# Spreading the factor sums of u over groups 0 to 3, with prefetched loads, a new step order in weave and one PSUM tile per out_half block

A Trainium2 kernel in Tile, reviewed for correctness before it was run.

## The reference

~~~python
import jax, jax.numpy as jnp
from jax import lax
import numpy as np
D_MODEL = 1024
BATCH = 1
SEQ = 512
DEPTH = 1
N_META = 16
POOL_WIDTH = D_MODEL
POOL_GROUPS = 4
POOL_GROUP_DIM = POOL_WIDTH // POOL_GROUPS
POOL_WINDOWS = (2, 4, 8, 16)
SSM_EXPAND = 2
D_INNER = SSM_EXPAND * D_MODEL
SSM_HEAD_DIM = 64
SSM_HEADS = D_INNER // SSM_HEAD_DIM
SSM_GROUPS = 8
HEADS_PER_GROUP = SSM_HEADS // SSM_GROUPS
D_STATE = 128
CONV_WIDTH = 4
CHUNK = 128
D_XBC = D_INNER + 2 * SSM_GROUPS * D_STATE
D_FF = 4 * D_MODEL
N_BRANCHES = 2
EPS = 1e-5
OFF_POOL = 0
OFF_Z = OFF_POOL + POOL_WIDTH
OFF_XBC = OFF_Z + D_INNER
OFF_DT = OFF_XBC + D_XBC
OFF_GATE = OFF_DT + SSM_HEADS
IN_COLS = OFF_GATE + N_BRANCHES * D_MODEL
kernel_name = "hybrid_pool_ssd_gated_parallel"
def rmsnorm(x, w):
    xf = x.astype(jnp.float32)
    xf = xf * lax.rsqrt(jnp.mean(xf * xf, axis=-1, keepdims=True) + EPS)
    return xf.astype(x.dtype) * w
def pool_mixer(u, w_group, scale):
    bsz, seqlen, _ = u.shape
    ug = u.reshape(bsz, seqlen, POOL_GROUPS, POOL_GROUP_DIM)
    pos = jnp.arange(seqlen)[None, :, None]
    outs = []
    for g, win in enumerate(POOL_WINDOWS):
        xg = ug[:, :, g, :]
        cs = jnp.cumsum(xg.astype(jnp.float32), axis=1)
        shifted = jnp.pad(cs, ((0, 0), (win, 0), (0, 0)))[:, :seqlen]
        count = jnp.minimum(pos + 1, win).astype(jnp.float32)
        mean = (cs - shifted) / count
        outs.append(mean.astype(u.dtype) - xg)
    pooled = jnp.stack(outs, axis=2)
    y = jnp.einsum("blgc,gcd->blgd", pooled, w_group).reshape(bsz, seqlen, POOL_WIDTH)
    return y * scale
def causal_depthwise_conv(x, w, b):
    seqlen = x.shape[1]
    xp = jnp.pad(x, ((0, 0), (CONV_WIDTH - 1, 0), (0, 0)))
    y = b
    for k in range(CONV_WIDTH):
        y = y + xp[:, k:k + seqlen] * w[k]
    return y
def ssd_chunked(x, dt, a, b_mat, c_mat):
    bsz, seqlen = x.shape[0], x.shape[1]
    pad = (-N_META) % CHUNK
    lp = seqlen + pad
    nc = lp // CHUNK
    def fpad(t):
        return jnp.pad(t, [(0, 0), (pad, 0)] + [(0, 0)] * (t.ndim - 2))
    xf = fpad(x).astype(jnp.float32)
    dtf = fpad(dt).astype(jnp.float32)
    bf = fpad(b_mat).astype(jnp.float32).reshape(bsz, nc, CHUNK, SSM_GROUPS, D_STATE)
    cf = fpad(c_mat).astype(jnp.float32).reshape(bsz, nc, CHUNK, SSM_GROUPS, D_STATE)
    xdt = (xf * dtf[..., None]).reshape(bsz, nc, CHUNK, SSM_GROUPS, HEADS_PER_GROUP, SSM_HEAD_DIM)
    a_dt = (dtf * a.astype(jnp.float32)).reshape(bsz, nc, CHUNK, SSM_GROUPS, HEADS_PER_GROUP)
    a_cs = jnp.cumsum(a_dt, axis=2)
    mask = jnp.tril(jnp.ones((CHUNK, CHUNK), dtype=bool))[:, :, None, None]
    diff = a_cs[:, :, :, None] - a_cs[:, :, None, :]
    lmat = jnp.exp(jnp.where(mask, diff, -jnp.inf))
    cb = jnp.einsum("bclgn,bcsgn->bclsg", cf, bf)
    y_diag = jnp.einsum("bclsg,bclsgr,bcsgrp->bclgrp", cb, lmat, xdt)
    decay_states = jnp.exp(a_cs[:, :, -1:] - a_cs)
    states = jnp.einsum("bclgn,bclgr,bclgrp->bcgrpn", bf, decay_states, xdt)
    chunk_decay = jnp.exp(a_cs[:, :, -1])
    def step(h, inp):
        dec, st = inp
        return dec[..., None, None] * h + st, h
    h0 = jnp.zeros((bsz, SSM_GROUPS, HEADS_PER_GROUP, SSM_HEAD_DIM, D_STATE), jnp.float32)
    _, prev = lax.scan(step, h0, (jnp.moveaxis(chunk_decay, 1, 0), jnp.moveaxis(states, 1, 0)))
    prev = jnp.moveaxis(prev, 0, 1)
    y_off = jnp.einsum("bclgn,bcgrpn,bclgr->bclgrp", cf, prev, jnp.exp(a_cs))
    y = (y_diag + y_off).reshape(bsz, lp, SSM_HEADS, SSM_HEAD_DIM)[:, pad:]
    return y.astype(x.dtype)
def mamba2_branch(z, xbc, dt_raw, conv_w, conv_b, dt_bias, a_log, d_skip, norm_w):
    bsz, seqlen, _ = z.shape
    xbc = jax.nn.silu(causal_depthwise_conv(xbc, conv_w, conv_b))
    xs = xbc[..., :D_INNER].reshape(bsz, seqlen, SSM_HEADS, SSM_HEAD_DIM)
    b_mat = xbc[..., D_INNER:D_INNER + SSM_GROUPS * D_STATE].reshape(bsz, seqlen, SSM_GROUPS, D_STATE)
    c_mat = xbc[..., D_INNER + SSM_GROUPS * D_STATE:].reshape(bsz, seqlen, SSM_GROUPS, D_STATE)
    dt = jax.nn.softplus(dt_raw + dt_bias)
    a = -jnp.exp(a_log)
    y = ssd_chunked(xs, dt, a, b_mat, c_mat) + xs * d_skip[:, None]
    y = y.reshape(bsz, seqlen, D_INNER) * jax.nn.silu(z)
    yg = y.reshape(bsz, seqlen, SSM_GROUPS, D_INNER // SSM_GROUPS).astype(jnp.float32)
    yg = yg * lax.rsqrt(jnp.mean(yg * yg, axis=-1, keepdims=True) + EPS)
    return yg.reshape(bsz, seqlen, D_INNER).astype(z.dtype) * norm_w
def setup_inputs(seed: int = 0) -> dict:
    key = jax.random.key(seed)
    ks = jax.random.split(key, 24)
    f32 = jnp.float32
    nrm = lambda k, shape, s: jax.random.normal(k, shape, f32) * s
    dt_init = jnp.exp(jax.random.uniform(ks[9], (DEPTH, SSM_HEADS), f32, np.log(1e-3), np.log(1e-1)))
    return {
        "x": nrm(ks[0], (BATCH, SEQ, D_MODEL), 1.0),
        "meta_tokens": nrm(ks[1], (N_META, D_MODEL), 1.0),
        "mix_norm_w": 1.0 + nrm(ks[2], (DEPTH, D_MODEL), 0.02),
        "w_in": nrm(ks[3], (DEPTH, D_MODEL, IN_COLS), D_MODEL ** -0.5),
        "b_gate": nrm(ks[4], (DEPTH, N_BRANCHES * D_MODEL), 0.02),
        "pool_w_group": nrm(ks[5], (DEPTH, POOL_GROUPS, POOL_GROUP_DIM, POOL_GROUP_DIM), POOL_GROUP_DIM ** -0.5),
        "pool_scale": 1.0 + nrm(ks[6], (DEPTH, POOL_WIDTH), 0.02),
        "w_pool_up": nrm(ks[7], (DEPTH, POOL_WIDTH, D_MODEL), POOL_WIDTH ** -0.5),
        "conv_w": nrm(ks[8], (DEPTH, CONV_WIDTH, D_XBC), CONV_WIDTH ** -0.5),
        "conv_b": nrm(ks[10], (DEPTH, D_XBC), 0.02),
        "dt_bias": dt_init + jnp.log(-jnp.expm1(-dt_init)),
        "a_log": jnp.log(jax.random.uniform(ks[11], (DEPTH, SSM_HEADS), f32, 1.0, 16.0)),
        "d_skip": 1.0 + nrm(ks[12], (DEPTH, SSM_HEADS), 0.02),
        "ssd_norm_w": 1.0 + nrm(ks[13], (DEPTH, D_INNER), 0.02),
        "w_ssd_out": nrm(ks[14], (DEPTH, D_INNER, D_MODEL), D_INNER ** -0.5),
        "w_o": nrm(ks[15], (DEPTH, D_MODEL, D_MODEL), D_MODEL ** -0.5),
        "mlp_norm_w": 1.0 + nrm(ks[16], (DEPTH, D_MODEL), 0.02),
        "w_ff1": nrm(ks[17], (DEPTH, D_MODEL, D_FF), D_MODEL ** -0.5),
        "w_ff2": nrm(ks[18], (DEPTH, D_FF, D_MODEL), 0.5 * D_FF ** -0.5),
        "final_norm_w": 1.0 + nrm(ks[19], (D_MODEL,), 0.02),
    }
def reference(x, meta_tokens, mix_norm_w, w_in, b_gate, pool_w_group, pool_scale, w_pool_up,
              conv_w, conv_b, dt_bias, a_log, d_skip, ssd_norm_w, w_ssd_out, w_o,
              mlp_norm_w, w_ff1, w_ff2, final_norm_w):
    bsz = x.shape[0]
    meta = jnp.broadcast_to(meta_tokens[None].astype(x.dtype), (bsz, N_META, D_MODEL))
    h = jnp.concatenate([meta, x], axis=1)
    for i in range(DEPTH):
        u = rmsnorm(h, mix_norm_w[i])
        proj = u @ w_in[i]
        u_pool = proj[..., OFF_POOL:OFF_Z]
        z = proj[..., OFF_Z:OFF_XBC]
        xbc = proj[..., OFF_XBC:OFF_DT]
        dt_raw = proj[..., OFF_DT:OFF_GATE]
        gates = jax.nn.sigmoid(proj[..., OFF_GATE:] + b_gate[i])
        gate_pool = gates[..., :D_MODEL]
        gate_ssd = gates[..., D_MODEL:]
        y_pool = pool_mixer(u_pool, pool_w_group[i], pool_scale[i]) @ w_pool_up[i]
        y_ssd = mamba2_branch(z, xbc, dt_raw, conv_w[i], conv_b[i], dt_bias[i], a_log[i],
                              d_skip[i], ssd_norm_w[i]) @ w_ssd_out[i]
        h = h + (gate_pool * y_pool + gate_ssd * y_ssd) @ w_o[i]
        v = rmsnorm(h, mlp_norm_w[i])
        hid = jax.nn.relu(v @ w_ff1[i])
        h = h + (hid * hid) @ w_ff2[i]
    out = rmsnorm(h, final_norm_w)
    return out[:, N_META:]
_drawn_inputs = setup_inputs
def setup_inputs(seed=0):
    import zlib
    import numpy as np
    out = dict(_drawn_inputs(seed))
    spreads = {}
    factors = {'mix_norm_w': 3.344,
     'b_gate': 8.0,
     'pool_scale': 6.852,
     'conv_b': 24.968,
     'd_skip': 64.0,
     'ssd_norm_w': 48.392,
     'mlp_norm_w': 16.776,
     'final_norm_w': 8.091}
    for name, (base, spread) in spreads.items():
        noise = np.random.default_rng([zlib.crc32(name.encode()), seed]).standard_normal(out[name].shape)
        drawn = base * np.exp(spread * noise) if base else spread * noise
        out[name] = __import__('jax').numpy.asarray(drawn.astype(out[name].dtype))
    for name, factor in factors.items():
        out[name] = (out[name] * factor).astype(out[name].dtype)
    return out
~~~

## The kernel before

This version passed the check below.

Parts that the change does not touch are left out, as marked.

~~~python
from contextlib import ExitStack, nullcontext
import numpy as np
import concourse.bass as bass
from concourse import mybir
from concourse._compat import with_exitstack
from concourse.masks import make_identity
F32 = mybir.dt.float32
F32R = mybir.dt.float32r
AF = mybir.ActivationFunctionType
ALU = mybir.AluOpType
P = 128
D = 1024
SEQ = 512
NM = 16
L = SEQ + NM
HALF = L // 2
NK = D // P
G = 8
R = 4
HEADS = 32
DI = 2048
FF = 4096
EPS = 1e-5
WIN = (2, 4, 8, 16)
OFF_Z = 1024
OFF_XBC = 3072
OFF_DT = 7168
OFF_GATE = 7200
V_MIX, V_BG, V_PS, V_CW, V_CB, V_DS, V_SN, V_MN, V_DTB, V_AL = (
    0, 8, 24, 32, 160, 192, 208, 224, 232, 233)
V_N = 234
GATES_FIRST = 4
GATE_AT = {1: 4, 2: 5, 3: 6}
POOL_ORDER = (3, 2, 1, 0)
MERGE = (0, 4, 1, 5, 2, 6, 3, 7)
WO_ORDER = [(q, i) for q in ("b11", "b12", "b22") for i in range(2)]
WARM = 9
SUMS_AT = {0: (0,), 1: (1,), 2: (2, 3)}
X_PAIRS = (4, 5, 6, 7)
BC_PAIRS = ()
PAIRS = [(k, g) for g in range(G) for k in "bx" if g in (BC_PAIRS if k == "b" else X_PAIRS)]
SETS_AT = {0: 1, 1: 1, 2: 2, 3: 1, 4: 2, 5: 2, 6: 1, 7: 1}
PIECES = {4: 21, 7: 14}
SETS_POOL = 0
PLAIN = 4
PARTS = ([(d, range(8, 12)) for d in range(2)] + [(d, range(12, 14)) for d in range(2)]
         + [(d, range(8, 14)) for d in range(2, NK)])
@with_exitstack
def kernel_body(ctx: ExitStack, tc, xT, x, w, fx, f1, f2, vec, fnw, out):
    nc = tc.nc
    act, dve, pe, pool = nc.scalar, nc.vector, nc.tensor, nc.gpsimd
    const = ctx.enter_context(tc.tile_pool(name="const", bufs=1, side="left"))
    wp = ctx.enter_context(tc.tile_pool(name="wp", bufs=4, side="left"))
    dram = ctx.enter_context(tc.tile_pool(name="dram", bufs=1, space=bass.MemoryType.DRAM))
    psa = ctx.enter_context(tc.tile_pool(name="psa", bufs=2, space=bass.MemoryType.PSUM))
    psb = ctx.enter_context(tc.tile_pool(name="psb", bufs=4, space=bass.MemoryType.PSUM))
# ... lines 57 to 59 left out
    def raw_tile(name):
        nraw[0] += 1
        if scan_raw and nraw[0] % 4 == 0:
            return scan_raw[0].tile([P, 1024], F32, tag="raw", name=name)
        return wp.tile([P, 1024], F32, tag="raw", name=name, bufs=3)
    def block_tiles():
        b = nblk[0]
        nblk[0] += 1
        return (b, raw_tile(f"raw{b}"),
                wp.tile([P, 1024], F32R, tag="whi", name=f"whi{b}"),
                wp.tile([P, 1024], F32R, tag="wlo", name=f"wlo{b}"))
    def block_load(t, c):
        nc.sync.dma_start(t[1][:, c], w[t[0], :, c])
    def block_part(t, c):
        block_load(t, c)
        block_split(t, c)
    def block_split(t, c, behind=None):
        b, raw, hi, lo = t
        act.copy(hi[:, c], raw[:, c])
        with tc.issue_after(behind.ins) if behind is not None else nullcontext():
            dve.tensor_tensor(lo[:, c], raw[:, c], hi[:, c].bitcast(F32), op=ALU.subtract)
    def block(behind=None):
        t = block_tiles()
        block_load(t, slice(0, 1024))
        block_split(t, slice(0, 1024), behind)
        return t[2:]
    def raw_block():
        b = nblk[0]
        nblk[0] += 1
        t = wp.tile([P, 1024], F32, tag="raw", name=f"raw{b}", bufs=3)
        nc.sync.dma_start(t, w[b])
        return t
    def split_form(src, c, name):
        hi = wp.tile([P, 1024], F32R, tag="whi", name=f"whi{name}")
        lo = wp.tile([P, 1024], F32R, tag="wlo", name=f"wlo{name}")
        act.copy(hi[:, c], src[:, c])
        dve.tensor_tensor(lo[:, c], src[:, c], hi[:, c].bitcast(F32), op=ALU.subtract)
        return hi, lo
    def units():
        while True:
            hi, lo = block()
            for j in range(NK):
                yield hi[:, j * P : (j + 1) * P], lo[:, j * P : (j + 1) * P]
    def mm3s(ps, pairs, first=True, last=True):
        for n, ((ah, al), (bh, bl)) in enumerate(pairs):
            pe.matmul(ps, ah, bh, start=first and n == 0, stop=False)
            pe.matmul(ps, ah, bl, start=False, stop=False)
        for n, ((ah, al), (bh, bl)) in enumerate(pairs):
            pe.matmul(ps, al, bh, start=False, stop=last and n == len(pairs) - 1)
    ident = const.tile([P, P], F32, name="ident")
    make_identity(nc, ident)
    ones_r = const.tile([P, P], F32R, name="ones_r")
    ones_f = const.tile([P, P], F32, name="ones_f")
    dve.memset(ones_f, 1.0)
    dve.tensor_copy(ones_r, ones_f)
    tri = const.tile([P, P], F32, name="tri")
    pool.affine_select(out=tri, in_=ones_f, compare_op=ALU.is_ge, fill=0.0, base=0,
                       pattern=[[1, P]], channel_multiplier=-1)
    eps = const.tile([P, 1], F32, name="eps")
    dve.memset(eps, EPS)
    vs = const.tile([P, V_N], F32, name="vs")
# ... lines 121 to 123 left out
    dtok = const.tile([P, 2, 4, HEADS], F32, name="dtok")
    dtm = const.tile([NM, 2, HEADS], F32, name="dtm")
    dec = const.tile([P, 4, HEADS], F32, name="dec")
    cdec = const.tile([P, 4, HEADS], F32, name="cdec")
    wmeta = const.tile([P, HEADS], F32, name="wmeta")
    seen = const.tile([P, 64], F32, name="seen")[:, :1]
    dve.memset(wmeta, 0.0)
    u_stack = ExitStack()
    up = u_stack.enter_context(tc.tile_pool(name="up", bufs=1, side="left"))
    uh = [up.tile([P, 64 + SEQ], F32R, name=f"uh{k}")[:, 64 - NM :] for k in range(NK)]
    ul = [up.tile([P, 64 + SEQ], F32R, name=f"ul{k}")[:, 64 - NM :] for k in range(NK)]
    gp_stack = ExitStack()
    gtp = gp_stack.enter_context(tc.tile_pool(name="gtp", bufs=2, side="left", reuse_waits="tile"))
    tf_stack = ExitStack()
    tf = tf_stack.enter_context(tc.tile_pool(name="tf", bufs=1, side="left", reuse_waits="tile"))
    T = {(n, p, k): tf.tile([P, L], F32R, name=f"t{n}{p}{k}") for n in "01" for p in "hl" for k in range(4)}
    gc_stack = ExitStack()
    gc = gc_stack.enter_context(tc.tile_pool(name="gc", bufs=2, side="left", reuse_waits="tile"))
    gate_d = [dram.tile([P, SEQ], F32, name=f"gate_d{d}") for d in range(NK)]
    acc_d = [dram.tile([P, SEQ], F32, name=f"acc_d{d}") for d in range(NK)]
    def psum2(name):
        return psa.tile([P, 1024], F32, tag="mm", name=name)
    def psum1(name):
        return psb.tile([P, 512], F32, tag="s", name=name)
# ... lines 148 to 154 left out
    def proj(outs, wblk, rhs):
        for part in range(2):
            for k in range(NK):
                wt = wblk[part][:, k * P : (k + 1) * P]
                for o, c in outs:
                    pe.matmul(o, wt, rhs[0][k][:, c], start=part == 0 and k == 0, stop=part == 1 and k == NK - 1)
                    if part == 0:
                        mm[0] = pe.matmul(o, wt, rhs[1][k][:, c], start=False, stop=False)
# ... lines 163 to 171 left out
    pre = pre_stack.enter_context(tc.tile_pool(name="pre", bufs=1, side="right"))
    xt = [pre.tile([P, L], F32, name=f"xt{k}") for k in range(NK)]
    xh = [pre.tile([P, 64 + SEQ], F32R, name=f"xh{k}")[:, 64 - NM :] for k in range(NK)]
    xl = [pre.tile([P, 64 + SEQ], F32R, name=f"xl{k}")[:, 64 - NM :] for k in range(NK)]
    pre.tile([P, 24], F32, name="x_pad")
    rsb = pre.tile([P, L], F32, name="rsb")
    q = pre.tile([P, L], F32, name="q")
    X, U = (xh, xl), (uh, ul)
    H = HEADS
    HF = (slice(0, HALF), slice(HALF, L))
# ... lines 182 to 186 left out
    wdt = pre.tile([P, NK, H], F32, tag="wdt", name="wdt")
    wB, wC = block_tiles(), block_tiles()
    e32 = pre.tile([P, 2 * H], F32, name="e32")[:, :H]
# ... lines 190 to 221 left out
    def square(k):
        if k == 0:
            act.activation(q, xt[k], AF.Square)
        else:
            s = pre.tile([P, L], F32, tag="sq", name=f"sq{k}", bufs=2)
# ... lines 227 to 242 left out
    dts_ = pre.tile([P, L], F32, tag="raw0", name="dtp", bufs=3)
# ... lines 244 to 251 left out
    def col_sums(name, qt, n2, tags, bufs=1):
        qh = n2.tile(list(qt.shape), F32R, tag=tags[0], name=f"qh{name}", bufs=bufs)
        ql = n2.tile(list(qt.shape), F32R, tag=tags[1], name=f"ql{name}", bufs=bufs)
# ... lines 255 to 257 left out
    NT = L // 6
# ... lines 259 to 261 left out
    rs = pre.tile([NT, 6], F32, name="rs")
    rsh = pre.tile([NT, 6], F32R, name="rsh")
    rsl = pre.tile([NT, 6], F32R, name="rsl")
# ... lines 265 to 269 left out
    for t, name in ((rsh, "dgh"), (rsl, "dgl")):
        d = pre.tile([NT, 6, NT], F32R, tag="sq", name=name, bufs=2)
# ... lines 272 to 282 left out
    dp = dts.enter_context(tc.tile_pool(name="dp", bufs=1, side="right"))
    W = P + NM
    def dtile(name):
        return dp.tile([P, W], F32, name=name)
# ... lines 287 to 293 left out
    ea = dp.tile([P, 1], F32, name="ea")
# ... lines 295 to 309 left out
    acs_d = dram.tile([H, SEQ], F32, name="acs_d")
    for c in range(4):
        nc.gpsimd.dma_start(acs_d[:, c * P : (c + 1) * P], acs[c * H : (c + 1) * H, :P])
    def dt_out():
        sel = pre.tile([P, 2, P], F32, tag="wdt", name="sel")
# ... lines 315 to 333 left out
    u_d = [dram.tile([P, L], F32, name=f"u_d{k}") for k in range(NK)]
# ... lines 335 to 354 left out
    def group_tiles(g):
        xc = gc.tile([P, 2, L], F32, tag="xc", name=f"xc{g}")
        bt = gc.tile([P, L], F32, tag="bt", name=f"bt{g}")
        ct = gc.tile([P, SEQ], F32, tag="ct", name=f"ct{g}")
        zt = gc.tile([P, 2, SEQ], F32, tag="zt", name=f"zt{g}", bufs=1)
        return xc, bt, ct, zt
    def first_raw(name, ps, skip):
        r = pre.tile([P, L - skip], F32, tag="raw0", name=f"raw0_{name}", bufs=3)
# ... lines 363 to 372 left out
    MULTIPLY = (("b11", "A11", 0, True, False), ("b21", "A12", 1, True, True), ("t2", "S2", 0, False, False),
                ("t1", "S1", 1, True, False), ("s3", "S3", 0, False, False), ("b22", "S4", 1, False, True),
                ("t4", "A22", 0, False, True))
    def pair_operands(i):
        s, h = divmod(i, 2)
        q = {"b11": B11, "b22": B22, "b21": B21}
        for a in range(0, 7, 2):
# ... lines 380 to 383 left out
            hi = wp.tile([P, 1024], F32R, tag="whi", name=f"whip{n}")
            lo = wp.tile([P, 1024], F32R, tag="wlo", name=f"wlop{n}")
            for j, m in enumerate(ms):
                src = fx[s, q[m]] if m in q else wsum["fx", s, m]
                nc.sync.dma_start(raw[:, 512 * j : 512 * (j + 1)], src[:, 512 * h : 512 * (h + 1)])
            c = slice(0, 512 * len(ms))
            block_split((n, raw, hi, lo), c)
            for j in range(len(ms)):
                yield hi[:, 512 * j : 512 * (j + 1)], lo[:, 512 * j : 512 * (j + 1)]
    def pair(kind, g, r):
        ps = psum2(f"pq{kind}{g}")
        banks = (ps[:, :HALF], ps[:, 512 : 512 + HALF])
        operands = pair_operands(PAIRS.index((kind, g)))
        one, two = HF
        for m, f, n, start, stop in MULTIPLY:
            o = banks[n]
            wt = next(operands)
            f = factor_u(f)
            for low in range(2):
                for k in range(4):
                    wk = wt[low][:, k * P : (k + 1) * P]
                    pe.matmul(o, wk, f[k][0], start=start and not low and k == 0,
                              stop=stop and low == 1 and k == 3, skip_group_check=True)
                    if not low:
                        pe.matmul(o, wk, f[k][1], start=False, stop=False, skip_group_check=True)
            if m == "b11":
                act.copy(r[0][:, one], o)
            elif m == "b21":
                dve.tensor_tensor(r[0][:, one], r[0][:, one], o, op=ALU.add)
            elif m == "t2":
                act.activation(r[1][:, one], o, AF.Copy, scale=-1.0)
            elif m == "t1":
                act.copy(r[1][:, two], o)
                yield
            elif m == "s3":
                dve.tensor_tensor(r[1][:, two], r[1][:, two], o, op=ALU.subtract)
            elif m == "b22":
                dve.tensor_tensor(r[1][:, one], r[1][:, one], o, op=ALU.add)
            else:
                act.copy(r[0][:, two], o)
    def raw_pair(kind, g):
        return [stg.tile([P, L], F32, tag=t, name=f"{t}{kind}{g}") for t in ("ra", "rb")]
    def group_proj(g, cur, gate=None):
        first = g == 0
        xc, bt, ct, zt = cur
        def plain(dst, t, skip):
            if first and (dst is bt or dst is ct):
                view = viewB if dst is bt else viewC
            else:
                runs, view = wide(psum2(f"px{g}_{t}"), skip)
                proj(runs, block(), X if first else U)
            conv(dst, first_raw(t, view, skip) if first else view, t)
        def z_half(ps, i):
            with tc.issue_after(done[0].ins) if g == 1 else nullcontext():
                wt = block()
            proj(narrow(ps), wt, X if first else U)
        bcs = ((bt, 16 + g, 0), (ct, 24 + g, NM - 4))
        xs = ((xc[:, 0, :], 2 * g, 0), (xc[:, 1, :], 2 * g + 1, 0))
        both = g in BC_PAIRS
        for kind, ts, paired in (("b", bcs, both), ("x", xs, g in X_PAIRS)):
            if paired:
                r = raw_pair(kind, g)
                yield from pair(kind, g, r)
                for (dst, t, skip), src in zip(ts, r):
                    conv(dst, src[:, skip:], t)
                yield
# ... lines 450 to 454 left out
            if both:
                i = 0 if kind == "b" else 1
                ps = psum2(f"pz{g}_{i}")[:, :SEQ]
                z_half(ps, i)
                z_ready[g] = act.activation(zt[:, i, :], ps, AF.Silu)
                yield
        if both:
            return
        if gate is not None:
            gate_pool(gate)
            yield
        ps = psum2(f"pz{g}")
        for i in range(2):
            z_half(ps[:, i * SEQ : (i + 1) * SEQ], i)
        zf = zt.rearrange("p i t -> p (i t)")
        if first:
            dve.tensor_tensor(zt, ps.rearrange("p (i t) -> p i t", i=2),
                              rsb[:, NM:].unsqueeze(1).to_broadcast([P, 2, SEQ]), op=ALU.mult)
            z_ready[g] = act.activation(zf, zf, AF.Silu)
        else:
            z_ready[g] = act.activation(zf, ps, AF.Silu)
        yield
    def bc(ap, n):
        return ap.unsqueeze(len(ap.shape)).to_broadcast(list(ap.shape) + [n])
    def ssd(g, cur):
        xc, bt, ct, zt = cur
# ... lines 481 to 484 left out
        abc = gs.tile([P, R, SEQ], F32, tag="abc", name=f"abc{g}")
        abc_load[g] = nc.gpsimd.dma_start(abc, acs_d[hs, :].partition_broadcast(P))
        xdt = gs.tile([P, 4, R, 64], F32, tag="xdt", name=f"xdt{g}")
        btok = gs.tile([P, 4, P], F32, tag="btok", name=f"btok{g}")
        xddm = gs.tile([P, R, 64], F32, tag="xddm", name=f"xddm{g}")
# ... lines 490 to 508 left out
        xdd = gs.tile([P, 3, R, 64], F32, tag="xdd", name=f"xdd{g}")
        x_decayed[g] = dve.tensor_tensor(xdd, xdt[:, :3, :, :], bc(dec[:, :3, hs], 64), op=ALU.mult)
        eb = gs.tile([P, 2, SEQ], F32, tag="eb", name=f"eb{g}")
        ap = abc.rearrange("p (i j) l -> p i j l", j=2)
        for j in range(2):
            js = slice(64 * j, 64 * j + 64)
            with tc.issue_after((z_ready if g in X_PAIRS[1:] else x_ready)[g].ins):
                act.activation(eb[js, :, :], ap[js, :, j, :], AF.Exp)
        dm = abc.rearrange("p r (c l) -> p r c l", c=4)
        for r in range(R):
# ... lines 519 to 532 left out
        pc = psum1(f"pcb{g}")
        with tc.issue_after(filled[g].ins) if g in X_PAIRS and g in filled else nullcontext():
            for c in range(4):
                pe.matmul(pc[:, c * P : (c + 1) * P], bt[:, tok(c)], ct[:, ctok(c)], start=True, stop=True)
        cbm = gs.tile([P, 4, P], F32, tag="cbm", name=f"cbm{g}")
        dve.tensor_tensor(cbm, pc.rearrange("p (c l) -> p c l", c=4),
                          tri.unsqueeze(1).to_broadcast([P, 4, P]), op=ALU.mult)
        st = [gs.tile([P, R, 64], F32, tag=f"st{c}", name=f"st{c}_{g}") for c in range(4)]
# ... lines 541 to 543 left out
        for c in range(3):
            pe.matmul(pv[c + 1], btok[:, c, :], xdd[:, c, :, :].rearrange("p r d -> p (r d)"),
                      start=True, stop=True)
        y_first[g] = st0 = act.copy(flat(st[0]), pv[0])
        if g == G - 1:
            with tc.issue_after(st0.ins):
                decay()
        for c in range(3):
            dve.tensor_tensor(st[c + 1], st[c], bc(cdec[:, c, hs], 64), op=ALU.mult)
            dve.tensor_tensor(flat(st[c + 1]), flat(st[c + 1]), pv[c + 1], op=ALU.add)
        for rs_ in ((slice(0, 2), slice(2, R)) if g == G - 1 else (slice(0, R),)):
            n = rs_.stop - rs_.start
            masked[g] = dve.tensor_tensor(dm[:, rs_], dm[:, rs_], cbm.unsqueeze(1).to_broadcast([P, n, 4, P]),
                                          op=ALU.mult)
        mark[0] = st[3][:, 0, :1]
        yield
        yt = gs.tile([P, 2, SEQ], F32, tag="yt", name=f"yt{g}")
# ... lines 561 to 579 left out
        sq = gs.tile([P, 2, SEQ], F32, tag="eb", name=f"sqg{g}")
        squared[g] = act.activation(sq, yt, AF.Square)
        dve.tensor_tensor(sq[:, 0, :], sq[:, 0, :], sq[:, 1, :], op=ALU.add)
        qh, ql = col_sums(f"g{g}", sq[:, 0, :], gs, ("btok", "cbm"))
# ... lines 584 to 588 left out
        rs = gs.tile([P, SEQ], F32, tag="cbm", name=f"rs{g}")
# ... lines 590 to 593 left out
        for i in range(2):
            y = yt[:, i, :]
            dve.scalar_tensor_tensor(y, y, col(V_SN, 2 * g + i), rs, op0=ALU.mult, op1=ALU.mult)
            yh = yp.tile([P, SEQ], F32R, tag="yh", name=f"yh{g}_{i}")
            yl = yp.tile([P, SEQ], F32R, tag="yl", name=f"yl{g}_{i}")
            act.copy(yh, y)
            dve.tensor_tensor(yl, y, yh.bitcast(F32), op=ALU.subtract)
            ys.append((yh, yl))
        yield
    done, abc_load, masked, y_first, squared, b_meta, x_decayed = {}, {}, {}, {}, {}, {}, {}
    def weave(a, b, n, sums, side):
        end = object()
        a, sums = [a], [sums]
        while a or b or side:
            for t in [a] + [b] * n:
                for q in (t, sums):
                    if q and next(q[0], end) is end:
                        q.pop(0)
            side = [q for q in side if next(q, end) is not end]
        for q in sums:
            for _ in q:
                pass
    m1 = {}
    def staged(name):
        return gtp.tile([P, SEQ], F32, tag="gt", name=name)
    def gate_pool(d, first=False):
        ps = psum2(f"pgp{d}")[:, :SEQ]
        proj(narrow(ps), block(), X if first else U)
        o = m1[d] if d in m1 else staged(f"gp{d}")
        if first:
            dve.tensor_tensor(o, ps, rsb[:, NM:], op=ALU.mult)
        act.activation(o, o if first else ps, AF.Sigmoid, bias=col(V_BG, d))
        if d not in m1:
            nc.scalar.dma_start(gate_d[d], o)
    sets = [("fx", n) for n in range(fx.shape[0])] + [
            ("f2", 0), ("f2", 1), ("f1", 0), ("f1", 1), ("f1", 2), ("f2", 2), ("f2", 3), ("f1", 3),
            ("f2", 4), ("f1", 4), ("f2", 5), ("f1", 5), ("f2", 6)]
    assert len(sets) == fx.shape[0] + f1.shape[0] + f2.shape[0]
    SUMS = {"fx": ("t1", "s3", "t2", "t4"), "f1": ("t1", "s3", "t2", "t4"), "f2": ("t1", "s3")}
    wsum = {(*t, n): dram.tile([P, 1040], F32, name="{}{}_{}".format(*t, n))[:, :1024]
            for t in sets for n in SUMS[t[0]]}
    def weight_steps():
        t = sets.pop(0)
        src = {"fx": fx, "f1": f1, "f2": f2}[t[0]][t[1]]
        o = {n: wsum[(*t, n)] for n in SUMS[t[0]]}
# ... lines 639 to 649 left out
    def weight_sums():
        for end in weight_steps():
            pass
        return end
    def weight_sums_at(n, pieces):
        total = sum(2 * len(SUMS[t[0]]) for t in sets[:n])
        steps = (e for _ in range(n) for e in weight_steps())
        put = i = 0
        while put < total:
            i += 1
            if put * pieces < i * total:
                at = pool.tensor_copy(seen, mark[0])
                with tc.issue_after(at.ins):
                    next(steps)
                put += 1
            yield
        assert next(steps, None) is None
    cur = group_tiles(0)
    for _ in group_proj(0, cur):
# ... lines 669 to 676 left out
    gs = gc_stack.enter_context(tc.tile_pool(name="gs", bufs=1, side="left", reuse_waits="tile"))
    yp = ctx.enter_context(tc.tile_pool(name="yp", bufs=8, side="right", reuse_waits="tile"))
    st_stack = ExitStack()
    stg = st_stack.enter_context(tc.tile_pool(name="stg", bufs=1, side="right", reuse_waits="tile"))
    scan_raw.append(stg)
    ys = []
    def ssd_out(d, ps, ks):
        wh, wl = block()
        cs = [slice(n * P, (n + 1) * P) for n in range(len(ks))]
        mm3s(ps, [((wh[:, c], wl[:, c]), ys[k]) for c, k in zip(cs, ks)])
    def out_half():
        for dd in range(4):
            ps = psum2(f"pso{dd}")
            for i in range(2):
                ssd_out(2 * dd + i, ps[:, i * SEQ : (i + 1) * SEQ], range(8))
                o = staged(f"so{2 * dd + i}")
                act.copy(o, ps[:, i * SEQ : (i + 1) * SEQ])
                nc.scalar.dma_start(acc_d[2 * dd + i], o)
                mark[0] = o[:, :1]
                yield
    def out_part():
        def get(n):
            t = block_tiles()
            block_load(t, slice(0, 1024))
            with tc.issue_after(b_meta[G - 1].ins) if n == 1 else nullcontext():
                act.copy(t[2], t[1])
            with tc.issue_after(x_decayed[G - 1].ins) if n == 1 else nullcontext():
                dve.tensor_tensor(t[3], t[1], t[2].bitcast(F32), op=ALU.subtract)
            return t
# ... lines 706 to 712 left out
        un = pieces()
        def part(ps, d, ks):
            mm3s(ps, [(next(un), ys[k]) for k in ks], ks[0] == 8, ks[-1] == 13)
        def add(ps, d):
            o = staged(f"sp{d}")
            act.copy(o, ps)
            nc.gpsimd.dma_start(acc_d[d], o, accum_op=ALU.add)
        ps = [psum2(f"psp{d}")[:, :SEQ] for d in range(2)]
        for d in range(2):
            part(ps[d], d, range(8, 12))
            yield
        late = [[(next(un), ys[k]) for k in (12, 13)] for d in range(2)]
        for o in ((0, 0), (1, 0), (0, 1)):
            for d in range(2):
                for n, (a, b) in enumerate(late[d]):
                    pe.matmul(ps[d], a[o[0]], b[o[1]], start=False, stop=o[1] == 1 and n == 1)
            yield
        for d in range(2):
            add(ps[d], d)
        for d in range(2, NK):
            ps = psum2(f"psp{d}")[:, :SEQ]
            part(ps, d, range(8, 14))
            add(ps, d)
            yield
    def sums_of_u(ks, g):
        one, two = HF
        def load(k):
            a, b = raw_pair("u", k)
            with tc.issue_after(abc_load[g].ins):
                for t, kk in ((a, k), (b, k + 4)):
                    nc.gpsimd.dma_start(t, u_d[kk])
            return a, b
        def combine(a, b, behind):
            with tc.issue_after(behind[g].ins):
                dve.tensor_tensor(b[:, two], a[:, two], b[:, two], op=ALU.subtract)
                dve.tensor_tensor(a[:, two], a[:, one], a[:, two], op=ALU.subtract)
                dve.tensor_tensor(a[:, one], b[:, two], a[:, one], op=ALU.subtract)
                dve.tensor_tensor(b[:, one], b[:, one], a[:, one], op=ALU.add)
        def form(k, n, src, behind):
            hi, lo = T[n, "h", k], T[n, "l", k]
            with tc.issue_after(behind[g].ins):
                act.copy(hi, src)
            dve.tensor_tensor(lo, src, hi.bitcast(F32), op=ALU.subtract)
        t = load(ks[0])
        yield
        combine(*t, masked)
        yield
        form(ks[0], "0", t[0], y_first)
        if len(ks) > 1:
            form(ks[0], "1", t[1], y_first)
            t = load(ks[1])
        yield
        yield
        if len(ks) > 1:
            combine(*t, squared)
            form(ks[1], "0", t[0], squared)
            yield
        form(ks[-1], "1", t[1], squared)
        yield
    for g in range(G):
        nxt = group_tiles(g + 1) if g + 1 < G else None
        fill = [group_proj(g + 1, nxt, GATE_AT.get(g))] if nxt else [out_part()]
        if g == 4:
            fill = [out_half()] + fill
        weave(ssd(g, cur), fill, 2 if g == 4 else 1, weight_sums_at(SETS_AT[g], PIECES.get(g, 12)),
              [sums_of_u(SUMS_AT[g], g)] if g in SUMS_AT else [])
        cur = nxt
    scan_raw.clear()
    gc_stack.close()
    st_stack.close()
    m1p = ctx.enter_context(tc.tile_pool(name="m1p", bufs=1, side="right", reuse_waits="tile"))
    m1.update((d, m1p.tile([P, SEQ], F32, tag=f"m1_{d}", name=f"m1_{d}")) for d in range(NK))
    acc_stack = ExitStack()
    accp = acc_stack.enter_context(tc.tile_pool(name="accp", bufs=1, side="right", reuse_waits="tile"))
    acc = [accp.tile([P, SEQ], F32, tag=f"acc{d}", name=f"acc{d}") for d in range(NK)]
    pool_stack = ExitStack()
    gp = pool_stack.enter_context(tc.tile_pool(name="gp", bufs=2, side="right", reuse_waits="tile"))
    yps, last, copied, mixed = {}, {}, {}, []
    def pool_tile(t):
        win = WIN[t // 2]
        ps = psum2(f"pp{t}")
        skip = min(NM - win, NM - 4)
        runs, view = wide(ps, skip)
        proj(runs, block(), U)
        u = gp.tile([P, L + 8], F32, tag="pu", name=f"pu{t}", bufs=4)[:, :L]
        act.copy(u[:, skip:], view)
        return averaged(t, u)
    def averaged(t, u):
        win = WIN[t // 2]
        s, wdt, lo_ = u, 1, min(NM - win, NM - 4)
        while wdt < win:
            o = gp.tile([P, L], F32, tag="pw", name=f"pw{t}_{wdt}")
# ... lines 805 to 810 left out
    def pooled_halves(t, s, copied=None):
        ph = gp.tile([P, SEQ], F32R, tag="ph", name=f"ph{t}", bufs=3)
        pl_ = gp.tile([P, SEQ], F32R, tag="pl", name=f"pl{t}", bufs=3)
        with tc.issue_after(copied.ins) if copied is not None else nullcontext():
            act.copy(ph, s[:, NM:])
        dve.tensor_tensor(pl_, s[:, NM:], ph.bitcast(F32), op=ALU.subtract)
        return ph, pl_
    def pool_pair(p, behind=None):
        a1, a2 = raw_block(), raw_block()
        sm = gp.tile([P, 1024], F32, tag="sm", name=f"sm{p}", bufs=1)
        h1, h2, both = slice(0, 512), slice(512, 1024), slice(0, 1024)
        fa = split_form(a1, both, f"A{p}")
        behind = behind or (None, None)
        with tc.issue_after(behind[0].ins) if behind[0] is not None else nullcontext():
            dve.tensor_tensor(sm[:, h1], a1[:, h1], a2[:, h1], op=ALU.add)
        with tc.issue_after(behind[1].ins) if behind[1] is not None else nullcontext():
            dve.tensor_tensor(sm[:, h2], sm[:, h1], a2[:, h2], op=ALU.add)
        fs = split_form(sm, both, f"S{p}")
# ... lines 829 to 832 left out
        r1, r2 = (gp.tile([P, L + 8], F32, tag="pu", name=f"pu{2 * p + i}", bufs=4)[:, :L] for i in range(2))
        c = psum2(f"pxx{p}")[:, :HALF]
        y, z = (psum1(f"p{i}{p}")[:, :HALF] for i in "yz")
        one, two = HF
        def product(ps, wf, h, f, start, stop):
            with tc.issue_after(last[p].ins) if p in last else nullcontext():
                f = factor_u(f)
                for low in range(2):
                    for k in range(4):
                        wt = wf[low][:, 512 * h + k * P : 512 * h + (k + 1) * P]
                        last[p] = pe.matmul(ps, wt, f[k][0], start=start and not low and k == 0,
                                            stop=stop and low == 1 and k == 3, skip_group_check=True)
                        if not low:
                            pe.matmul(ps, wt, f[k][1], start=False, stop=False, skip_group_check=True)
        product(c, fa, 0, "A11", True, False)
        act.copy(r1[:, one], c)
        product(y, fa, 1, "A12", True, True)
        dve.tensor_tensor(r1[:, one], r1[:, one], y, op=ALU.add)
        product(c, fs, 1, "S2", False, False)
        act.activation(r2[:, one], c, AF.Copy, scale=-1.0)
        product(z, fs, 0, "S1", True, False)
        copied[p] = act.copy(r2[:, two], z)
        product(c, fd, 0, "S3", False, False)
        dve.tensor_tensor(r2[:, two], r2[:, two], c, op=ALU.subtract)
        product(z, fb, 1, "S4", False, True)
        dve.tensor_tensor(r2[:, one], r2[:, one], z, op=ALU.add)
        second = averaged(2 * p + 1, r2)
        product(c, fd, 1, "A22", False, True)
        act.copy(r1[:, two], c)
        return [averaged(2 * p, r1), second]
    def pool_mix(gi, pooled, wgb):
        ps = [psum1(f"pg{gi}_{j}") for j in range(2)]
        wh, wl = wgb
        for j in range(2):
            os = [(gi % 2) * 512 + k * 256 + j * P for k in range(2)]
            mm3s(ps[j], [((wh[:, o : o + P], wl[:, o : o + P]), pooled[k]) for k, o in enumerate(os)])
        for j in range(2):
            t = 2 * gi + j
            h = yp.tile([P, SEQ], F32R, tag="yh", name=f"yph{t}")
            l = yp.tile([P, SEQ], F32R, tag="yl", name=f"ypl{t}")
# ... lines 873 to 876 left out
    def gate_ssd(d):
        ps = psum1(f"pgs{d}")
        proj(narrow(ps), block(), U)
        gt = gtp.tile([P, SEQ], F32, tag="gt", name=f"gs{d}")
# ... lines 881 to 884 left out
    for _ in range(SETS_POOL):
        with tc.issue_after(t_load.ins):
            t_load = weight_sums()
    pend = [pooled_halves(*pool_tile(2 * POOL_ORDER[0] + i)) for i in range(2)]
    un = units()
    psl_add = []
    for d in range(NK):
        ps = psum1(f"psl{d}")
        mm3s(ps, [(next(un), ys[k]) for k in (14, 15)])
        psl_add.append(dve.tensor_tensor(acc[d], acc[d], ps, op=ALU.add))
    wgb = block(psl_add[2])
    gate_pool(NK - 1)
# ... lines 897 to 899 left out
    for n in range(1, 4):
# ... lines 901 to 905 left out
        else:
            gts.append(gate_ssd(MERGE[len(gts)]))
        pend = [pooled_halves(*a, copied.get(ahead)) for a in pend]
        with tc.issue_after(last[ahead].ins) if n < 3 else nullcontext():
# ... lines 910 to 918 left out
    wop = wo_stack.enter_context(tc.tile_pool(name="wop", bufs=1, side="right", reuse_waits="tile"))
    mg_stack = ExitStack()
    mgp = mg_stack.enter_context(tc.tile_pool(name="mgp", bufs=1, side="right", reuse_waits="tile"))
    T1, T2 = slice(0, 256), slice(256, 512)
    F = {}
    def halves(names, src, hi, lo, cs):
        act.copy(hi[:, cs], src)
        dve.tensor_tensor(lo[:, cs], src, hi[:, cs].bitcast(F32), op=ALU.subtract)
# ... lines 927 to 929 left out
    a1h = [mgp.tile([P, SEQ], F32R, name=f"a1h{i}") for i in range(2)]
    a1l = mgp.tile([P, SEQ], F32R, name="a1l")
    def factor11(k, lo):
        hi = a1h[k // 2][:, 256 * (k % 2) : 256 * (k % 2) + 256]
        halves([("A11", k)], acc[k][:, T1], hi, lo, T1)
    def lows(k):
        if k == 0:
            return [mgp.tile([P, SEQ], F32R, name=f"l0_{i}") for i in range(3)]
        return [p.tile([P, SEQ], F32R, tag=f"{t}{d}", name=f"l{k}_{t}{d}")
                for p, t in ((m1p, "m1_"), (accp, "acc")) for d in (k - 1, k + 3)]
    def factors(d):
# ... lines 941 to 954 left out
        for names, t, name, lo in ((("S1", "S2"), s12, "sa", ls[0]), (("A12", "A22"), a2, "a2", ls[1]),
                                   (("S4", "S3"), s43, "sb", ls[2])):
            hi = mgp.tile([P, SEQ], F32R, name=f"{name}h{k}")
            halves([(n, k) for n in names], t, hi, lo, slice(0, SEQ))
    woq = {}
    def wo_load(name, i, pool=wop):
        b = nblk[0]
        nblk[0] += 1
        t = pool.tile([P, 1024], F32, name=f"wo{name}_{i}")
        nc.sync.dma_start(t, w[b])
        woq[name, i] = t
    def split(src):
        hi = wp.tile([P, 1024], F32R, tag="whi", name=f"shi{nsplit[0]}")
        lo = wp.tile([P, 1024], F32R, tag="wlo", name=f"slo{nsplit[0]}")
# ... lines 969 to 999 left out
    hp_ = ctx.enter_context(tc.tile_pool(name="hp", bufs=1, side="left", reuse_waits="tile"))
    ht = hp_.tile([P, 4, D], F32, name="ht")
    ssum = hp_.tile([P, 4, 2], F32, name="ssum")
# ... lines 1003 to 1007 left out
    vf = ctx.enter_context(tc.tile_pool(name="vf", bufs=1, side="left", reuse_waits="tile"))
    vf.tile([P, 48], F32, name="v_pad")
    v32 = [vf.tile([P, SEQ], F32, tag=f"v{k}", name=f"vf{k}") for k in range(NK)]
    wo2_stack = ExitStack()
    wo2p = wo2_stack.enter_context(tc.tile_pool(name="wo2p", bufs=1, side="left", reuse_waits="tile"))
    for i in range(2):
        wo_load("b21", i, wo2p)
    vh = [yp.tile([P, SEQ], F32R, tag="yh", name=f"vh{k}") for k in range(NK)]
    vl = [yp.tile([P, SEQ], F32R, tag="yl", name=f"vl{k}") for k in range(NK)]
# ... lines 1017 to 1037 left out
    ADD, SUB = ALU.add, ALU.subtract
# ... lines 1039 to 1112 left out
    def ff1_begin(c, f):
        wh, wl = block()
        return psum1(f"pf{c}_{f}"), wh, wl
    def ff1_part(p, ks, first, last):
        ps, wh, wl = p
        cs = [slice(k * P, (k + 1) * P) for k in ks]
# ... lines 1119 to 1133 left out
    tmp = ctx.enter_context(tc.tile_pool(name="tmp", bufs=3, side="left", reuse_waits="tile"))
    hid = ctx.enter_context(tc.tile_pool(name="hid", bufs=2, side="right", reuse_waits="tile"))
    fa = ctx.enter_context(tc.tile_pool(name="fa", bufs=1, side="right"))
    qp = ctx.enter_context(tc.tile_pool(name="qp", bufs=4, side="left", reuse_waits="tile"))
    m2 = fa.tile([P, 4], F32, name="m2")
    be = fa.tile([P, 4], F32, name="be")
    fs = fa.tile([P, 4, 3], F32, name="fs")
    A12, A22, A11, S4, S1, S2, S3 = range(7)
    NC = 8
    hids = {}
    def quarter(name, src):
        t = qp.tile([P, 1024], F32, tag="quarter", name=name)
        nc.sync.dma_start(t, src)
        return t
    def pair_tile(n):
        return tmp.tile([P, 4, 256], F32, tag="relu", name=f"r{n}")
# ... lines 1150 to 1172 left out
    def ff1_operands():
        seq = [(n, m) for n in range(PLAIN, 16) for m in ff1_order(n)]
        for a in range(0, len(seq), 2):
            raw = wp.tile([P, 1024], F32, tag="raw", name=f"rawf{a}", bufs=3)
# ... lines 1177 to 1185 left out
    V = {}
    def factor(name):
        T = {"A11": T1, "A12": T1, "A22": T2}
# ... lines 1189 to 1192 left out
    def sums_of_v(k):
        o = (4, 6, 6, None)[k]
        if o is None:
            v2 = qp.tile([P, 1024], F32, tag="quarter", name=f"vs_{k}")
            v2 = [v2[:, :512], v2[:, 512:]]
        else:
            v2 = [m1p.tile([P, SEQ], F32, tag=f"m1_{o + i}", name=f"vs{k}_{i}") for i in range(2)]
# ... lines 1200 to 1207 left out
        for i, names in enumerate((("S1", "S2"), ("S4", "S3"))):
            src = v2[i]
            h = m1p.tile([P, SEQ], F32R, tag=f"m1_{2 * k + i}", name=f"vsh{k}_{i}")
            l = vf.tile([P, SEQ], F32R, tag=f"v{k + 4 * i}", name=f"vsl{k}_{i}")
# ... lines 1212 to 1263 left out
    def left_factors(n, r):
        c, p = divmod(n, 2)
        if p == 0:
            hids[c] = [hid.tile([P, 2, 7, 256], F32R, tag=t, name=f"{t}{c}") for t in ("hh", "hl")]
# ... lines 1268 to 1295 left out
    def squares(t, c, n, src):
        j = m1p.tile([P, SEQ], F32, tag=f"m1_{t}", name=f"sq{t}_{n}")
        act.activation(j[:, : c.stop - c.start], src, AF.Square, accum_out=fs[:, t, n : n + 1])
    outs = {}
    def finish(t, n):
        rt = fa.tile([P, 2], F32, name=f"rt{t}")
# ... lines 1302 to 1384 left out
    fw = qp.tile([P, D], F32, tag="quarter", name="fw")
    nc.gpsimd.dma_start(fw, fnw.partition_broadcast(P))
    lastp = psum2("last")
    rq = qp.tile([P, 1024], F32R, tag="quarter", name="rq")
# ... lines 1389 to 1392 left out
    for t in range(4):
        T, st = t // 2, slice((t % 2) * P, (t % 2 + 1) * P)
        n = 0
        for half in range(2):
            parts = [(0, 512)] if half == 0 or t < 3 else [(0, 256), (256, 256)]
            for a, m in parts:
# ... lines 1399 to 1421 left out
                if t not in outs:
                    outs[t] = tmp.tile([P, D], F32, tag="relu", name=f"out{t}")
# ... lines 1424 to 1517 left out
def _vectors(i):
    c = lambda a: a.reshape(-1, P).T
    cw = i["conv_w"][0]
    parts = [
# ... lines 1522 to 1525 left out
        np.tile(i["dt_bias"][0], P // HEADS)[:, None], np.tile(i["a_log"][0], P // HEADS)[:, None],
    ]
    return np.ascontiguousarray(np.concatenate(parts, 1))
def kernel(**inputs):
# ... lines 1530 to 1547 left out
    args = [nc.dram_tensor(n, a.shape, mybir.dt.from_np(a.dtype), kind="ExternalInput").ap()
            for n, a in arrays.items()]
    args.append(nc.dram_tensor("out_dram", (SEQ, D), F32, kind="ExternalOutput").ap())
# ... lines 1551 to 1555 left out
~~~

## The change

The sums of u that feed the seven-product pair multiplications were bunched as one set in group 0, one in group 1 and two in group 2. This version does one set in each of groups 0 to 3, loads the next set's raw rows while the current group still runs, and forms the two halves of each set in consecutive steps. `weave` now advances the side work straight after the scan, ahead of the next group's projections. `out_half` takes a fresh PSUM tile for each output block, and group 4's exponentials are queued behind its z activation like those of the later pair groups.

~~~diff
--- before.py
+++ after.py
@@ -34,9 +34,9 @@
 POOL_ORDER = (3, 2, 1, 0)
 MERGE = (0, 4, 1, 5, 2, 6, 3, 7)
 WO_ORDER = [(q, i) for q in ("b11", "b12", "b22") for i in range(2)]
 WARM = 9
-SUMS_AT = {0: (0,), 1: (1,), 2: (2, 3)}
+SUMS_AT = range(4)
 X_PAIRS = (4, 5, 6, 7)
 BC_PAIRS = ()
 PAIRS = [(k, g) for g in range(G) for k in "bx" if g in (BC_PAIRS if k == "b" else X_PAIRS)]
 SETS_AT = {0: 1, 1: 1, 2: 2, 3: 1, 4: 2, 5: 2, 6: 1, 7: 1}
@@ -511,9 +511,9 @@
         eb = gs.tile([P, 2, SEQ], F32, tag="eb", name=f"eb{g}")
         ap = abc.rearrange("p (i j) l -> p i j l", j=2)
         for j in range(2):
             js = slice(64 * j, 64 * j + 64)
-            with tc.issue_after((z_ready if g in X_PAIRS[1:] else x_ready)[g].ins):
+            with tc.issue_after((z_ready if g in X_PAIRS else x_ready)[g].ins):
                 act.activation(eb[js, :, :], ap[js, :, j, :], AF.Exp)
         dm = abc.rearrange("p r (c l) -> p r c l", c=4)
         for r in range(R):
             for c in range(4):
@@ -604,13 +604,15 @@
     def weave(a, b, n, sums, side):
         end = object()
         a, sums = [a], [sums]
         while a or b or side:
-            for t in [a] + [b] * n:
-                for q in (t, sums):
-                    if q and next(q[0], end) is end:
-                        q.pop(0)
-            side = [q for q in side if next(q, end) is not end]
+            for i, t in enumerate([a] + [b] * n):
+                if t and next(t[0], end) is end:
+                    t.pop(0)
+                if i == 0:
+                    side = [q for q in side if next(q, end) is not end]
+                if sums and next(sums[0], end) is end:
+                    sums.pop(0)
         for q in sums:
             for _ in q:
                 pass
     m1 = {}
@@ -685,13 +687,13 @@
         cs = [slice(n * P, (n + 1) * P) for n in range(len(ks))]
         mm3s(ps, [((wh[:, c], wl[:, c]), ys[k]) for c, k in zip(cs, ks)])
     def out_half():
         for dd in range(4):
-            ps = psum2(f"pso{dd}")
             for i in range(2):
-                ssd_out(2 * dd + i, ps[:, i * SEQ : (i + 1) * SEQ], range(8))
+                ps = psum2(f"pso{2 * dd + i}")[:, :SEQ]
+                ssd_out(2 * dd + i, ps, range(8))
                 o = staged(f"so{2 * dd + i}")
-                act.copy(o, ps[:, i * SEQ : (i + 1) * SEQ])
+                act.copy(o, ps)
                 nc.scalar.dma_start(acc_d[2 * dd + i], o)
                 mark[0] = o[:, :1]
                 yield
     def out_part():
@@ -733,50 +735,44 @@
             ps = psum2(f"psp{d}")[:, :SEQ]
             part(ps, d, range(8, 14))
             add(ps, d)
             yield
-    def sums_of_u(ks, g):
+    u_raw = []
+    def sums_of_u(g):
         one, two = HF
         def load(k):
-            a, b = raw_pair("u", k)
+            raw = raw_pair("u", k)
             with tc.issue_after(abc_load[g].ins):
-                for t, kk in ((a, k), (b, k + 4)):
+                for t, kk in zip(raw, (k, k + 4)):
                     nc.gpsimd.dma_start(t, u_d[kk])
-            return a, b
-        def combine(a, b, behind):
-            with tc.issue_after(behind[g].ins):
-                dve.tensor_tensor(b[:, two], a[:, two], b[:, two], op=ALU.subtract)
-                dve.tensor_tensor(a[:, two], a[:, one], a[:, two], op=ALU.subtract)
-                dve.tensor_tensor(a[:, one], b[:, two], a[:, one], op=ALU.subtract)
-                dve.tensor_tensor(b[:, one], b[:, one], a[:, one], op=ALU.add)
-        def form(k, n, src, behind):
-            hi, lo = T[n, "h", k], T[n, "l", k]
-            with tc.issue_after(behind[g].ins):
+            u_raw.append(raw)
+        if g == 0:
+            load(0)
+        yield
+        a, b = u_raw[g]
+        with tc.issue_after(masked[g].ins):
+            dve.tensor_tensor(b[:, two], a[:, two], b[:, two], op=ALU.subtract)
+            dve.tensor_tensor(a[:, two], a[:, one], a[:, two], op=ALU.subtract)
+            dve.tensor_tensor(a[:, one], b[:, two], a[:, one], op=ALU.subtract)
+            dve.tensor_tensor(b[:, one], b[:, one], a[:, one], op=ALU.add)
+        yield
+        for n, src in zip("01", u_raw[g]):
+            hi, lo = T[n, "h", g], T[n, "l", g]
+            with tc.issue_after(y_first[g].ins):
                 act.copy(hi, src)
             dve.tensor_tensor(lo, src, hi.bitcast(F32), op=ALU.subtract)
-        t = load(ks[0])
-        yield
-        combine(*t, masked)
-        yield
-        form(ks[0], "0", t[0], y_first)
-        if len(ks) > 1:
-            form(ks[0], "1", t[1], y_first)
-            t = load(ks[1])
-        yield
-        yield
-        if len(ks) > 1:
-            combine(*t, squared)
-            form(ks[1], "0", t[0], squared)
-            yield
-        form(ks[-1], "1", t[1], squared)
+            if n == "0":
+                yield
+        if g < 3:
+            load(g + 1)
         yield
     for g in range(G):
         nxt = group_tiles(g + 1) if g + 1 < G else None
         fill = [group_proj(g + 1, nxt, GATE_AT.get(g))] if nxt else [out_part()]
         if g == 4:
             fill = [out_half()] + fill
         weave(ssd(g, cur), fill, 2 if g == 4 else 1, weight_sums_at(SETS_AT[g], PIECES.get(g, 12)),
-              [sums_of_u(SUMS_AT[g], g)] if g in SUMS_AT else [])
+              [sums_of_u(g)] if g in SUMS_AT else [])
         cur = nxt
     scan_raw.clear()
     gc_stack.close()
     st_stack.close()
~~~

## The check

The check is the build for the chip, then a run in the instruction-level simulator with its race detector on. The run must end, and the outputs must be finite and agree with the reference within bounds. The ways it can end:

A. it passes
B. a data race: two accesses to the same memory (SBUF, PSUM or DRAM) that nothing orders, a PSUM bank conflict among them
C. a semaphore race: a wait that different increments can meet, or an increment or clear that is not ordered with a wait and can change what the wait sees
D. deadlock or hang: instructions wait on each other for ever, whether the build finds the cycle, the simulator stops, or the run times out
E. NaN or inf turns up in an output or on the way
F. wrong values: finite, but they differ from the reference by more than the check allows
G. a read of memory that was never written or still holds another tile's data, or an access out of bounds
H. the build refuses the kernel: no space, an operand or instruction that the hardware rules do not allow, or a check of the builder such as low-precision accumulation
I. the chip stops the program with an error

## The review, before the run

**Checked and found safe**

- `u_raw` indices: `load(0)` runs in group 0 and `load(g + 1)` in groups 0 to 2, so `u_raw[g]` exists when group g indexes it.
- Anchors: `abc_load[g]` is set in the first scan step. The old side work already used `masked[g]` in trip 2 and `y_first[g]` in trip 3. The scan still advances first, so all three exist.
- Combine arithmetic is unchanged. It leaves `a` = [S2 | S3] and `b` = [S4 | S1], so `T["0"]` holds S2 and S3, and `T["1"]` holds S4 and S1.
- `ra`/`rb` in groups 0 to 2: `load(g + 1)` is traced after both forms of set g. `group_proj(1..3)` takes no raw pair.
- `out_half`: each block is a full start-to-stop chain in one bank of its own `mm` tile, evacuated before the yield. Fewer tiles stay open across steps than before, and the names `pso0` to `pso7` are distinct.
- `mark[0]`: the order of scan, sums and fill is kept, and side work never sets it.
- `z_ready[4]` is created while group 3 drains its fill. It precedes `ssd(4)` and is an ACT instruction, as `eb`'s writer is.

**Least trusted place: group 3, set 3 against the first pair**

Previously all four sets were done by the end of group 2. Now set 3 is formed during group 3, the same weave that runs `group_proj(4)`, and 4 is in `X_PAIRS`. Its `pair("x", 4)` reads `T[..., 0..3]`.

Side steps for g = 3:
- Trip 1: nothing.
- Trip 2: combine.
- Trip 3: form "0", then `if n == "0": yield`.
- Trip 4: form "1".

Fill steps for `group_proj(4)`:
- `BC_PAIRS` is empty, so bt and ct go through `plain`. The loop around them is hidden in five omitted lines. The natural reading is one yield per `plain`, so bt is trip 1 and ct is trip 2.
- `PIECES[4] = 21` fits this. Group 4 makes three sums calls a trip, and seven trips hold 14 fill calls. Those are 8 useful `out_half` calls, its end, and 5 for `group_proj(5)`: bt, ct, two pair steps and z.
- The pair therefore starts in trip 3.

The first pair segment runs b11, b21, t2 (S2) and t1 (S1). The generator yields only after `act.copy(r[1][:, two], o)` under `m == "t1"`. So the S1 matmuls, k = 0..3, are traced in trip 3.

S1 for k = 3 is the second half of `T["1", "h", 3]` and `T["1", "l", 3]`. Their only writers are the trip-4 `act.copy(hi, src)` and the subtract after it. Moving side work ahead of the fill saves S2, formed in trip 3 just before. It does not save S1, which lands one trip late.

No read-after-write edge can exist for a writer that comes later in the trace. The matmuls name tiles that nothing has written. The later form becomes a write-after-read successor of those matmuls.

`rb` has the same shift. t2 writes `r[1]`, the new `rb` tile, in trip 3, while set 3's `rb` is still to be read in trip 4. With one slot, the new tile waits for a reader that itself sits behind the S1 matmuls. If a reader must wait for its tile's slot, this closes a build-time cycle.

The design is safe only if the hidden lines yield at least three times before the pair. The just-in-time split suggests such a count, but five lines leave little room for it.

**Numerics**

The formulas, splits and operand order are unchanged. Nothing points to a plain tolerance failure.

**Chances**

A 33%, B 1%, C 1%, D 18%, E 4%, F 2%, G 35%, H 5%, I 1%.

Forecast: G

## The result

The version deadlocked.

~~~text
DeadlockException: Deadlock detected!
Tile abc5_3691 (needed by I-3692, InstDMACopy from kernel.py::486) is waiting for a slot of tag 'abc' of pool 'gs' (bufs=1); all of that tag's slots are held by abc4_2932.
Tile rbx4_2648 (needed by I-2702, InstActivation from kernel.py::414) is waiting for a slot of tag 'rb' of pool 'stg' (bufs=1); all of that tag's slots are held by rbu3_2222.
Tile btok4_2935 (needed by I-2942, InstTensorCopy from kernel.py::494) is waiting for a slot of tag 'btok' of pool 'gs' (bufs=1); all of that tag's slots are held by qhg3_2805.
Tile raw44_3346 (needed by I-3349, InstDMACopy from kernel.py::72) is waiting for a slot of tag 'raw' of pool 'stg' (bufs=1); all of that tag's slots are held by raw40_3175.
Tile whi40_3176 (needed by I-3179, InstTensorCopy from kernel.py::78) is waiting for a slot of tag 'whi' of pool 'wp' (bufs=4); all of that tag's slots are held by whi39_3119, whip1_2684, whip2_2739, whip3_2772.
Tile pso3_3117 (needed by I-3124, InstMatmult from kernel.py::105) is waiting for a slot of tag 'mm' of pool 'psa' (bufs=2); all of that tag's slots are held by pqx4_2649, pso2_3083.
Tile so2_3114 (needed by I-3115, InstTensorCopy from kernel.py::695) is waiting for a slot of tag 'gt' of pool 'gtp' (bufs=2); all of that tag's slots are held by so0_3015, so1_3051.
Tile raw45_3419 (needed by I-3422, InstDMACopy from kernel.py::72) is waiting for a slot of tag 'raw' of pool 'wp' (bufs=3); all of that tag's slots are held by raw41_3211, raw42_3265, raw43_3301.
If the tiles on a line above must be live at the same time, raise bufs= for their tag or give some of them another tag.
  line 1547, in kernel: with tile.TileContext(nc) as tc:
~~~

## The repair

A later version passed the same check. Against the failing version:

~~~diff
--- before.py
+++ after.py
@@ -748,25 +748,26 @@
         if g == 0:
             load(0)
         yield
         a, b = u_raw[g]
         with tc.issue_after(masked[g].ins):
             dve.tensor_tensor(b[:, two], a[:, two], b[:, two], op=ALU.subtract)
             dve.tensor_tensor(a[:, two], a[:, one], a[:, two], op=ALU.subtract)
             dve.tensor_tensor(a[:, one], b[:, two], a[:, one], op=ALU.subtract)
             dve.tensor_tensor(b[:, one], b[:, one], a[:, one], op=ALU.add)
-        yield
+        if g < 3:
+            yield
         for n, src in zip("01", u_raw[g]):
             hi, lo = T[n, "h", g], T[n, "l", g]
             with tc.issue_after(y_first[g].ins):
                 act.copy(hi, src)
             dve.tensor_tensor(lo, src, hi.bitcast(F32), op=ALU.subtract)
-            if n == "0":
+            if n == "0" and g < 3:
                 yield
         if g < 3:
             load(g + 1)
         yield
     for g in range(G):
         nxt = group_tiles(g + 1) if g + 1 < G else None
         fill = [group_proj(g + 1, nxt, GATE_AT.get(g))] if nxt else [out_part()]
         if g == 4:
             fill = [out_half()] + fill
~~~

## Which parts matter

Each of these was run through the same check:

- only the part of the repair at lines 757 to 757 (from `yield`) of the failing version: passed the check
- only the part of the repair at lines 763 to 763 (from `if n == "0":`) of the failing version: passed the check

## Why

**Where the fault is**

`SUMS_AT = range(4)` moves set 3 of the sums of u into the group 3 weave. That weave also runs `group_proj(4)`, the first group whose x blocks go through `pair`. The pair reads the factors `T[..., 0..3]`, and both sides use tag `rb` of pool `stg`, which has `bufs=1`.

For g = 3 the side generator takes one step per trip:
- trip 1: nothing
- trip 2: the combine
- trip 3: form "0", then `if n == "0": yield`
- trip 4: form "1", which reads `rbu3` and writes `T["1", "h", 3]` and `T["1", "l", 3]`

The yields before the pair are in omitted lines. The part runs settle the trip: with form "1" in trip 3 the check passes, and in trip 4 it deadlocks. Side work precedes the fill within a trip, so the pair's first segment belongs to trip 3.

**Counting to the message's instruction**

- `rbx4_2648` and `pqx4_2649` open the pair.
- Three tiles, two DMAs and a two-instruction split take 2650 to 2656.
- b11 has 12 matmuls (2657 to 2668) and a copy (2669). b21 has 12 more and an add (2682).
- The next operand tiles follow, with `whip1_2684` among them as printed, and the split ends at 2689.
- The t2 matmuls are 2690 to 2701, so I-2702 is `act.activation(r[1][:, one], o, AF.Copy, scale=-1.0)`, the first write of `rbx4`.
- The S1 matmuls are 2703 to 2714.

**The cycle**

In code order the sequence is I-2702 (waiter), then the S1 matmuls, then form "1" (the last reads of the holder `rbu3`).

- I-2702 waits for the `rb` slot, which is free only after form "1" has read `rbu3`.
- Form "1" overwrites tiles that the S1 matmuls name earlier, so it must follow them.
- The S1 matmuls evidently did not run. `whip1` carries the weights of t2 and of t1, the product with S1, and is still held. I-2702 is reported as waiting for its slot, so the t2 matmuls that it reads have likely run; they follow the copy into `rbx4`'s sibling and read what form "0" wrote, so that sibling has its slot and form "0" is done, which leaves S1 as the blocked reader.

The likeliest reason is that `T["1", "h", 3]` has no slot before its first write, and that first write is form "1". S1 and form "1" then wait on each other, and I-2702 waits behind them.

Several other lines follow from the stuck pair. It keeps `whip1` to `whip3`, so `whi40` waits. It keeps `pqx4`, one of the two `mm` slots (`pso2` holds the other), so `pso3` waits.

**The repair**

Either condition, `g < 3` on the first yield or `and g < 3` on the second, puts form "1" in trip 3 ahead of the fill. Each alone passed, so the pair of them is more than is needed. The S1 matmuls then follow the writer of their operands, and `rbx4` waits for reads traced before it. This cures the order and silences nothing.

The new order in `weave`, the per-block PSUM tiles in `out_half` and the `z_ready` anchor for group 4 all stay in the passing version, so none of them by itself makes this check fail.

The tool's hint to raise `bufs` is not run. It would leave S1 traced before its factor exists.

**Not settled**

The message does not print the edge that holds S1. It also does not show why `qhg3`, `so0` and `so1` were still held. The part runs do not separate the `rb` slot from the late factor, because both parts move both.

## On a chip

The build stopped, so no program reached a chip. The order itself is bad and not merely disliked by a checker: in code order S1 uses a factor before it is formed, and an unsatisfiable set of waits is a listed cause of kernel hangs in the Trainium skill's page "Debugging Trainium Hangs". That a hand-synchronised version in this order would hang or multiply stale bytes rests on the code alone (not run).

## The review in hindsight

The review found the right place and the right cause: form "1" in trip 4, the S1 matmuls in trip 3, and the same shift in `rb`. The part runs confirm its trip count. It chose G over D, 35% against 18%.

The review was right that "No read-after-write edge can exist for a writer that comes later in the trace. The matmuls name tiles that nothing has written." What went wrong is the step from there to G: the forecast takes it that the build would finish and the simulator would catch the read.

The next paragraph had the rest: "If a reader must wait for its tile's slot, this closes a build-time cycle." That condition was left open instead of being followed. A tile receives its slot at its first write, so `T["1", "h", 3]` has no address when S1 is to be placed, and its first write must itself follow S1.

With `stg` at `bufs=1`, writing the three events in code order (t2's write of `rbx4`, S1's reads, form "1"'s reads of `rbu3`) shows a waiter ahead of its holder's last reader. That alone is no cycle, since other ready work may be reordered; what closes it is that form "1" must follow S1, whose factor is not yet written. Slot cycles are found when the kernel is built, before any simulated read, so D comes first.

## What to carry to other kernels

When producer and consumer generators are stepped together, write out which trip traces each write and each read, and compare them in code order whenever a step moves to another group. A consumer traced before its producer, sharing a one-slot tag with it, can show up as a slot deadlock at build time rather than as an unwritten read in the simulator. Moving the producer's step ahead of the consumer cured it here, and one yield fewer was enough.
